# A change to a kernel

A Trainium2 kernel in raw Bass. Each change is traced through the code before it is run; then its result is given, and at the end why.

## The inputs

From the reference program:

~~~python
D_MODEL = 1024
BATCH = 1
SEQ = 256
DEPTH = 2
N_MIXERS = 2
N_META = 16
Q_BLOCK = 128
SB_HEADS = 16
SB_HEAD_DIM = D_MODEL // SB_HEADS
DIFF_HEAD_DIM = 64
DIFF_HEADS = D_MODEL // (2 * DIFF_HEAD_DIM)
ROPE_THETA = 10000.0
D_FF = 2816
N_EXPERTS = 8
TOP_K = 2
D_FF_EXPERT = 3584
NORM_EPS = 1e-6
N_SB = (DEPTH + 1) // 2
N_DIFF = DEPTH // 2
N_DENSE = (DEPTH + 1) // 2
N_MOE = DEPTH // 2
kernel_name = "hybrid_stickbreaking_diffattn_moe"
_drawn_inputs = setup_inputs
def setup_inputs(seed: int = 0) -> dict:
    key = jax.random.key(seed)
    ks = jax.random.split(key, 20)
    f32 = jnp.float32
    def w(k, shape, fan_in):
        return jax.random.normal(k, shape, f32) * (fan_in ** -0.5)
    return {
        "x": jax.random.normal(ks[0], (BATCH, SEQ, D_MODEL), f32),
        "meta_tokens": jax.random.normal(ks[1], (N_META, D_MODEL), f32),
        "norm_gains": 1.0 + 0.05 * jax.random.normal(ks[2], (DEPTH, 2, D_MODEL), f32),
        "sb_w_qkv": w(ks[3], (N_SB, D_MODEL, 3 * D_MODEL), D_MODEL),
        "sb_w_o": w(ks[4], (N_SB, D_MODEL, D_MODEL), D_MODEL),
        "diff_w_qkv": w(ks[5], (N_DIFF, D_MODEL, 3 * D_MODEL), D_MODEL),
        "diff_w_o": w(ks[6], (N_DIFF, D_MODEL, D_MODEL), D_MODEL),
        "diff_subln": 1.0 + 0.05 * jax.random.normal(ks[7], (N_DIFF, 2 * DIFF_HEAD_DIM), f32),
        "diff_lambda_q1": 0.1 * jax.random.normal(ks[8], (N_DIFF, DIFF_HEAD_DIM), f32),
        "diff_lambda_k1": 0.1 * jax.random.normal(ks[9], (N_DIFF, DIFF_HEAD_DIM), f32),
        "diff_lambda_q2": 0.1 * jax.random.normal(ks[10], (N_DIFF, DIFF_HEAD_DIM), f32),
        "diff_lambda_k2": 0.1 * jax.random.normal(ks[11], (N_DIFF, DIFF_HEAD_DIM), f32),
        "ffn_w_gate": w(ks[12], (N_DENSE, D_MODEL, D_FF), D_MODEL),
        "ffn_w_up": w(ks[13], (N_DENSE, D_MODEL, D_FF), D_MODEL),
        "ffn_w_down": w(ks[14], (N_DENSE, D_FF, D_MODEL), D_FF),
        "moe_router": w(ks[15], (N_MOE, D_MODEL, N_EXPERTS), D_MODEL),
        "moe_w_gate": w(ks[16], (N_MOE, N_EXPERTS, D_MODEL, D_FF_EXPERT), D_MODEL),
        "moe_w_up": w(ks[17], (N_MOE, N_EXPERTS, D_MODEL, D_FF_EXPERT), D_MODEL),
        "moe_w_down": w(ks[18], (N_MOE, N_EXPERTS, D_FF_EXPERT, D_MODEL), D_FF_EXPERT),
        "final_norm": 1.0 + 0.05 * jax.random.normal(ks[19], (D_MODEL,), f32),
    }
def setup_inputs(seed=0):
    import zlib
    import numpy as np
    out = dict(_drawn_inputs(seed))
    spreads = {}
    factors = {'diff_lambda_k1': 8.0, 'diff_lambda_q2': 8.0}
    for name, (base, spread) in spreads.items():
        noise = np.random.default_rng([zlib.crc32(name.encode()), seed]).standard_normal(out[name].shape)
        drawn = base * np.exp(spread * noise) if base else spread * noise
        out[name] = __import__('jax').numpy.asarray(drawn.astype(out[name].dtype))
    for name, factor in factors.items():
        out[name] = (out[name] * factor).astype(out[name].dtype)
    return out
~~~

## The kernel

This version passes the check below. Parts that the changes do not touch are left out, as marked.

~~~python
import math
from contextlib import ExitStack
import numpy as np
import concourse.bass as bass
from concourse import mybir
F32 = mybir.dt.float32
F32R = mybir.dt.float32r
I32 = mybir.dt.int32
ALU = mybir.AluOpType
ACT = mybir.ActivationFunctionType
AX_X = mybir.AxisListType.X
P = 128
D = 1024
KD = D // P
META = 16
SEQ = 256
L = META + SEQ
HD = 64
SB_HEADS = D // HD
DIFF_HEADS = D // (2 * HD)
FF = 2816
NF = FF // P
E = 8
FE = 3584
EPS = 1e-6
LAMBDA_INIT = 0.8 - 0.6 * math.exp(-0.3)
SCALE = HD ** -0.5
MASKED = -1e30
CHUNK = 4096
WIDE = CHUNK // KD
HALF = WIDE // P * P
QT = SEQ // P
BANK = 512
KT2 = (2 * P, 0, L - 2 * P)
KT0 = (0, KT2[1] + KT2[2], L)
KT1 = (P, KT0[1] + KT0[2], L - P)
KEY_TILES = (KT0, KT1, KT2)
SCW = KT1[1] + KT1[2]
DIAG = KT2[2] + P
PAIRS = SB_HEADS // 2
SCORES = (2, 4)
PV_BANK, VT_BANK = 6, 7
C_SB_QKV = 0
C_SB_O = PAIRS
C_UP = C_SB_O + 2
N_UP = -(-FF // WIDE)
C_DOWN = C_UP + 2 * N_UP
N_DOWN = -(-NF // 4)
C_D_QKV = C_DOWN + N_DOWN
C_D_O = C_D_QKV + DIFF_HEADS
C_MOE = C_D_O + 2
FC = FE // WIDE
CPU = 3 * FC
PIECES = 2 * CPU
PIECE = CHUNK // 2
RAW_SLOTS, SPLIT_SLOTS = 7, 3
MAX_UNITS = E + 3
STORED = E - 1
SUMS = (4, 7, 5, 6)
O_BANKS = (0, 1, 2, 3, VT_BANK, SCORES[1], SCORES[1] + 1, PV_BANK)
# ... lines 61 to 66 stand in the diff
SILU = "silu_and_others"
SQRT = "sqrt_and_others"
TOKENS0 = (0, P, 2 * P)
TOKENS1 = (0, META, META + P)
def tile_rows(firsts, t):
    return (firsts + (L,))[t + 1] - firsts[t]
def up_tiles(i):
    return min(4, NF - 4 * i)
def constants():
    r = np.arange(P)
    ident = np.eye(P, dtype=np.float32)
    from_here = (r[:, None] >= r[None, :]).astype(np.float32)
    ones = np.ones((P, P), np.float32)
    before = (r[:, None] < r[None, :]).astype(np.float32)
    strict = np.where(r[:, None] < r[None, :], np.float32(0), np.float32(MASKED)).astype(np.float32)
    causal_bias = np.zeros((P, L), np.float32)
    causal_bias[:, L - P:] = np.where(r[None, :] <= r[:, None], 0.0, MASKED)
    inv = (np.float32(10000.0) ** (-np.arange(0, HD, 2, dtype=np.float32) / np.float32(HD))).astype(np.float32)
    ang = np.arange(L, dtype=np.float32)[None, :] * inv[r % HD // 32 * 16 + r % 16][:, None]
    cos = np.cos(ang).astype(np.float32)
    sin = (np.sin(ang) * np.where(r % 32 < 16, -1.0, 1.0)[:, None]).astype(np.float32)
    slots = np.broadcast_to(np.arange(1, P + 1, dtype=np.float32), (P, P))
    numbers = np.broadcast_to(np.arange(E, dtype=np.float32), (P, E))
    earlier = np.arange(E)[None, :] < np.arange(E)[:, None]
    ahead = np.broadcast_to(np.where(earlier, np.float32(-1.2e-38), np.float32(0)).reshape(1, E * E), (P, E * E))
    return {
        "c_base": np.concatenate([ident, ones], 1),
        "c_stick": np.concatenate([-from_here, -ones, ident, strict[:, 0:KT2[2]], strict], 1).astype(np.float32),
        "c_diff": np.concatenate([causal_bias, cos, sin], 1).astype(np.float32),
        "c_route": np.concatenate([before, slots, ahead, numbers], 1).astype(np.float32),
        "c_zero": np.zeros((P, D), np.float32),
    }
def build(nc, x, meta, gains, sb_qkv, sb_o, d_qkv, d_o, subln, lq1, lk1, lq2, lk2,
          ffn_gate, ffn_up, ffn_down, router, moe_gate, moe_up, moe_down, final_norm,
          c_base, c_stick, c_diff, c_route, c_zero, out):
    ctx = ExitStack()
    with ctx:
        def sb(name, shape, dt=F32, where=ctx):
            return where.enter_context(nc.sbuf_tensor(name, shape, dt))
        def sem(name):
            return ctx.enter_context(nc.semaphore(name))
        ps = ctx.enter_context(nc.psum_tensor("ps", [P, 8, BANK], F32))
        raw = sb("raw", [P, 3, CHUNK])
        wh = sb("wh", [P, 2, CHUNK], F32R)
        wl = sb("wl", [P, 2, CHUNK], F32R)
# ... lines 112 to 130 left out
        nd = DIFF_HEADS * SEQ
# ... lines 132 to 134 left out
        def parts(own):
            return (sb("xh", [P, KD * L + P - META], F32R, where=own),
# ... lines 137 to 153 left out
        def layer1(own):
            b = {"q": sb("q1", [P, 2, SEQ], where=own), "k": sb("k1", [P, 2, L], where=own),
                 "oh": sb("oh1", [P, nd], F32R, where=own), "ol": sb("ol1", [P, nd], F32R, where=own),
                 "con": sb("con", [P, 3 * L], where=own), "stat": sb("stat", [P, 2, 16], where=own)}
            for name in ("cos_q", "by_cos_q", "swap_q", "sq", "o"):
                b[name] = sb("head_" + name, [P, SEQ], where=own)
            for name in ("by_cos_k", "swap_k"):
                b[name] = sb("head_" + name, [P, L], where=own)
            b["sin_q"] = sb("head_sin_q", [P, SEQ], where=own)
            for name in ("vT", "v"):
                b[name] = sb("head_" + name, [P, 2, 3 * P], where=own)
            b["wT"] = sb("wT", [P, 3 * P + SEQ], where=own)
            return b
        def experts(own):
# ... lines 168 to 171 left out
            for name, width in (("payT", SEQ), ("gh", KD * P), ("gl", KD * P), ("eah", 2 * BANK), ("eal", 2 * BANK)):
                b[name] = sb(name, [P, width], F32R, where=own)
            for name, shape in (("acc", [P, QT, D]), ("rank", [P, 2, QT, E, E]), ("lgT", [E, SEQ]), ("r", [P, 10, QT, E]),
# ... lines 175 to 180 left out
        xh, xl = phase(parts)
# ... lines 182 to 199 left out
        dve_step, act_step = sem("dve_step"), sem("act_step")
        residual, squared, summed, rooted = sem("residual"), sem("squared"), sem("summed"), sem("rooted")
        square_sum = sem("square_sum")
        rs_ready = sem("rs_ready")
        xh_ready, xl_ready, gained = sem("xh_ready"), sem("xl_ready"), sem("gained")
# ... lines 205 to 214 left out
        by_cos_ready, vT_ev, wh_half = sem("by_cos_ready"), sem("vT_ev"), sem("wh_half")
        tables, rope_done = sem("tables"), sem("rope_done")
        swapped = sem("swapped")
# ... lines 218 to 247 left out
        sources += [by_head[i] for i in range(DIFF_HEADS)] + [cols(d_o[0], i) for i in range(2)]
# ... lines 249 to 267 left out
        def split_free(u, p, first):
            return u * PIECES + C_MOE + (-1 if first and p == 0 else p + 1 - SPLIT_SLOTS)
# ... lines 270 to 282 left out
        def _(sp):
# ... lines 284 to 287 left out
            sp.dma_start(tokens_in[0:META, 2, :], x[0, 2 * P - META:SEQ]).then_inc(x_in, 16)
            sp.wait_ge(vec_in, 96)
            for c, src in enumerate(sources):
# ... lines 291 to 293 left out
                if c in by_three:
                    dst = dst.rearrange("p (k s n) -> p k s n", s=3, n=P)
                    for part_ in range(3):
                        sp.dma_start(dst[:, :, part_], src[part_]).then_inc(raw_landed[c % 3], 16)
                else:
                    dst = dst.rearrange("p (k n) -> p k n", n=src.shape[2])
                    sp.dma_start(dst, src).then_inc(raw_landed[c % 3], 16)
            def load_unit(u, e, first=False):
                for p in range(PIECES):
                    kind, i = unit_chunks[p // 2]
                    if first and p < RAW_SLOTS:
# ... lines 305 to 307 left out
                    src = weights_of[kind][bass.ds(e * (FC * 2 * P) + P * (2 * i + p % 2), P), :]
                    sp.dma_start(raw_piece(p), src).then_inc(piece_landed[p % RAW_SLOTS], 16)
            load_unit(0, 0, first=True)
# ... lines 311 to 318 left out
            def store(t, half):
                s = slice(half * BANK, (half + 1) * BANK)
# ... lines 321 to 400 left out
        def _(act):
# ... lines 402 to 408 left out
            def split_high_half(c, half):
# ... lines 410 to 413 left out
                s = slice(half * size[c] // 2, (half + 1) * size[c] // 2)
# ... lines 415 to 420 left out
            def gained_high(n, k):
                act.activation(xh[:, k * L:(k + 1) * L], hT[:, k, :], ACT.Identity,
                               scale=vecs[:, n * KD + k:n * KD + k + 1]).then_inc(xh_ready, 1)
            def square(n, k):
                act.activation(xn3[:, k, :], hT[:, k, :], ACT.Square).then_inc(squared, 1)
            def root(n):
# ... lines 427 to 429 left out
                act.activation(rs[:], rs[:], ACT.Exp, scale=-0.5).then_inc(rooted, 1)
# ... lines 431 to 438 left out
            for n in (0, 2, 3, 5):
# ... lines 440 to 442 left out
                src = ps[:, n, 0:4 * w].rearrange("p (k t) -> p k t", t=w)
                act.copy(hT[:, 4 * g:4 * g + 4, t * P:t * P + w], src).then_inc(turned_act, 1)
# ... lines 445 to 453 left out
            for k in range(KD):
                square(0, k)
# ... lines 456 to 471 left out
                act.activation(a, ps[:, s0:s0 + 2, 0:SCW], ACT.Abs).then_inc(abs_done, 1)
                act.wait_ge(abs_done, p + 1)
                act.activation(a, a, ACT.Exp, scale=-1.0).then_inc(exp_done, 1)
                act.wait_ge(exp_done, p + 1)
                act.activation(a, a, ACT.Ln, bias=1.0).then_inc(log_done, 1)
            def pair_keep_high(p):
                act.wait_ge(soft_ready, p + 1)
                if p:
                    act.wait_ge(soft_done, p)
                act.copy(b0["keep_h"][:], b0["soft"][:]).then_inc(kh_ready, 1)
            def pair_out_high(p):
                act.wait_ge(pv_done, p + 1)
                act.copy(b0["oh"][:, p * L:(p + 1) * L], ps[:, PV_BANK, 0:L]).then_inc(oh_ready, 1)
            for s in range(1, PAIRS + 2):
                if s >= 2:
                    pair_exponents(s - 2)
                if s <= PAIRS:
                    split_high(s + 1)
                if s >= 2:
                    pair_out_high(s - 2)
                if s <= PAIRS:
                    pair_softplus(s - 1)
                    pair_keep_high(s - 1)
            def residual_tile(n, k):
                act.wait_ge(residual, KD * (n - 1) + k + 1)
                gained_high(n, k)
            for k in range(KD):
                residual_tile(1, k)
                if k == 3:
                    split_high(C_SB_O + 2)
            for k in range(KD):
                square(1, k)
            split_high(C_SB_O + 3)
            root(1)
            for i in range(N_UP):
                for f in range(4 * i, 4 * i + up_tiles(i)):
                    act.wait_ge(g_free, f + 1)
                    act.activation(xn3[:, f % 8, :], xn3[:, f % 8, :], ACT.Silu).then_inc(sil_ready, 1)
                split_high(C_UP + 2 * i + 2)
                for f in range(4 * i, 4 * i + up_tiles(i)):
                    act.wait_ge(prod_ready, f + 1)
                    act.copy(bf["ah"][:, f, :], xn3[:, f % 8, :]).then_inc(ah_ready, 1)
                split_high(C_UP + 2 * i + 3)
            act.preload_act_table_set(LOG_EXP)
            for i in range(N_DOWN):
# ... lines 517 to 523 stand in the diff
                act.wait_ge(sub_sum, n + 1)
                a_step(act.activation(b1["sq"][:], ps[:, DO_BANK, SEQ:2 * SEQ], ACT.Ln, bias=eps[:, 0:1], scale=1.0 / (2 * HD)))
                act.activation(b1["sq"][:], b1["sq"][:], ACT.Exp, scale=-0.5).then_inc(sub_root, 1)
            def head_out_high(n):
                act.wait_ge(sub_ready, n + 1)
                act.copy(b1["oh"][:, n * SEQ:(n + 1) * SEQ], b1["o"][:]).then_inc(oh_ready, 1)
            def head_weights(n):
                act.wait_ge(wt_done, n + 1)
                if n:
                    act.wait_ge(do_done, n)
                wT = b1["wT"]
                act.copy(wT[:, 0:3 * P], ps[:, WT_BANK, 0:3 * P]).then_inc(wt_ev, 1)
                ends = wT[0:META, 3 * P:].rearrange("p (a b) -> p a b", b=P)
                act.copy(ends, ps[0:META, TURN_BANK:WT_BANK + 1, 3 * P:]).then_inc(wt_ev, 1)
            def head_exponents(n):
                act.wait_ge(max_ready, n + 1)
                st = b1["stat"][:, n % 2, :]
                for j in range(4):
                    w = SHORT if j < 2 else L
                    pr = probs[:, n % 2, j, 0:w]
                    act.activation(pr, pr, ACT.Exp, bias=st[:, 4 + j:5 + j],
                                   accum_out=st[:, 8 + j:9 + j]).then_inc(probs_ready, 1)
            def head_scale(n):
                act.wait_ge(part_ready, n + 1)
                st = b1["stat"][:, n % 2, :]
                for t in range(2):
                    p1 = probs[:, n % 2, 2 * t, 0:SHORT if t == 0 else L]
                    act.mul(p1, p1, st[:, 8 + 2 * t:9 + 2 * t]).then_inc(scaled_ready, 1)
            def head_out(n):
                act.wait_ge(do_done, n + 1)
                if n:
                    act.wait_ge(ol_ready, KD + n)
                act.copy(b1["o"][:], ps[:, DO_BANK, 0:SEQ]).then_inc(do_ev, 1)
                act.activation(b1["sq"][:], ps[:, DO_BANK, 0:SEQ], ACT.Square).then_inc(do_ev, 1)
            def head_values(n):
                act.wait_ge(v_turned, PAIRS + n + 1)
                if n >= 2:
                    act.wait_ge(do_done, n - 1)
                act.copy(b1["v"][:, n % 2, :], ps[:, TURN_BANK, 0:3 * P]).then_inc(v_ev, 1)
            for s in range(DIFF_HEADS + 3):
                if s >= 3:
                    head_norm(s - 3)
                if 1 <= s <= DIFF_HEADS:
                    split_high_half(C_D_QKV + s + 1, 0)
                if s >= 3:
                    head_out_high(s - 3)
                if 1 <= s <= DIFF_HEADS:
                    split_high_half(C_D_QKV + s + 1, 1)
                if 2 <= s <= DIFF_HEADS + 1:
                    head_weights(s - 2)
                if 1 <= s <= DIFF_HEADS:
# ... lines 575 to 577 left out
                if 2 <= s <= DIFF_HEADS + 1:
                    head_out(s - 2)
                if 1 <= s <= DIFF_HEADS:
# ... lines 581 to 592 left out
            def unit_split(u, p, first=False):
                act.wait_ge(piece_landed[p % RAW_SLOTS], u * (16 * PIECES // RAW_SLOTS) + 16 * (p // RAW_SLOTS + 1))
                act.wait_ge(wh_used, split_free(u, p, first))
                act.wait_ge(wl_ready, split_free(u, p, first))
# ... lines 597 to 599 left out
            unit_split(0, 0, first=True)
# ... lines 601 to 607 left out
            act.copy(bm["lgT"][:], ps[0:E, 7, 0:SEQ]).then_inc(lgT_ev, 1)
# ... lines 609 to 611 left out
            act.activation(small[:, 16:18], small[:, 16:18], ACT.Exp, scale=-0.5).then_inc(rooted, 1)
# ... lines 613 to 617 left out
            def gathered_high(k):
                for h in range(2):
                    act.wait_ge(gathered, k * 2 + h - 1)
                    s = slice(h * BANK, (h + 1) * BANK)
# ... lines 622 to 638 left out
            def unit_body(u, scatter, first=False):
# ... lines 640 to 642 left out
                for j, (kind, i) in enumerate(unit_chunks):
# ... lines 644 to 656 left out
                    if kind == "d" and i + 1 < FC:
                        if scatter and i + 1 == 3:
                            act.wait_ge(payT_done, u + 1)
                            act.copy(bm["payT"][:], ps[:, 7, 0:SEQ]).then_inc(payT_ev, 1)
                        if not scatter and i + 1 == FC - 1:
                            gathered_high(u + 2)
                    if first and j < 2:
                        scale_tokens(2 * j)
                        scale_tokens(2 * j + 1)
            unit_body(0, False, first=True)
# ... lines 667 to 714 left out
        def _(dve):
# ... lines 716 to 727 left out
            def gained_low(n, k):
                dve.wait_ge(xh_ready, KD * n + k + 1)
                s = slice(k * L, (k + 1) * L)
                dve.scalar_tensor_tensor(out=xl[:, s], in0=hT[:, k, :], scalar=vecs[:, n * KD + k:n * KD + k + 1],
                                         in1=raw_f(xh[:, s]), op0=ALU.mult, op1=ALU.subtract).then_inc(xl_ready, 1)
# ... lines 733 to 737 left out
            def polish(n):
                dve.wait_ge(rooted, n + 1)
# ... lines 740 to 755 left out
            for n in (1, 4):
                dve.wait_ge(turned, n + 1)
                src = ps[:, n, :].rearrange("p (k t) -> p k t", t=P)
                dve.tensor_copy(hT[:, 4 * (n // 3):4 * (n // 3) + 4, P:2 * P], src).then_inc(turned_dve, 1)
# ... lines 760 to 802 left out
            def pair_out_low(p):
                dve.wait_ge(oh_ready, p + 1)
                s = slice(p * L, (p + 1) * L)
                dve.tensor_tensor(b0["ol"][:, s], ps[:, PV_BANK, 0:L], raw_f(b0["oh"][:, s]), ALU.subtract).then_inc(ol_ready, 1)
            def split_low_half(c, half):
# ... lines 808 to 811 left out
                s = slice(half * size[c] // 2, (half + 1) * size[c] // 2)
# ... lines 813 to 850 left out
                        dve.wait_ge(al_ready, f - 7)
                    dve.tensor_tensor(xn3[:, f % 8, :], ps[:, f % 4, 0:L], rs[:], ALU.mult).then_inc(g_free, 1)
                split_low(C_UP + 2 * i + 2)
                for f in range(4 * i, 4 * i + up_tiles(i)):
                    dve.wait_ge(sil_ready, f + 1)
                    dve.tensor_tensor(xn3[:, f % 8, :], xn3[:, f % 8, :], rs[:], ALU.mult).then_inc(sil_scaled, 1)
                for f in range(4 * i, 4 * i + up_tiles(i)):
                    await_tile(dve, u_done, 3 * i, C_UP + 2 * i + 1, f - 4 * i, up_tiles(i))
                    dve.wait_ge(sil_scaled, f + 1)
                    dve.tensor_tensor(xn3[:, f % 8, :], xn3[:, f % 8, :], ps[:, 4 + f % 4, 0:L],
                                      ALU.mult).then_inc(prod_ready, 1)
                    if f > 4 * i:
                        feed_low(f - 1)
                feed_low(f)
                split_low(C_UP + 2 * i + 3)
            for i in range(N_DOWN):
                if i == N_DOWN - 1:
                    split_low(C_DOWN + i + 1)
                    for n in range(KD):
                        await_tile(dve, add_done, 6, C_DOWN + i, n, KD)
                        add_tile(n, n)
                        if n:
                            gained_low(2, n - 1)
                    gained_low(2, KD - 1)
                    sum_squares(2)
                    dve.memset(b1["vT"][:, :, L:], 0.0).then_inc(pads, 1)
                    split_low(C_DOWN + i + 2)
                if i < N_DOWN - 2:
                    split_low(C_DOWN + i + 2)
            polish(2)
            dve.wait_ge(diff_in, 16)
            dve.scalar_tensor_tensor(out=b1["cos_q"][:], in0=cos[:, META:L], scalar=SCALE, in1=rs[:, META:L],
                                     op0=ALU.mult, op1=ALU.mult).then_inc(tables, 1)
            dve.scalar_tensor_tensor(out=b1["sin_q"][:], in0=sin[:, META:L], scalar=SCALE, in1=rs[:, META:L],
                                     op0=ALU.mult, op1=ALU.mult).then_inc(tables, 1)
            dve.wait_ge(tables, 2)
            dve.tensor_tensor(cos, cos, rs[:], ALU.mult).then_inc(tables, 1)
            dve.tensor_tensor(sin, sin, rs[:], ALU.mult).then_inc(tables, 1)
            dve.wait_ge(tables, 4)
            def head_vT(s):
                dve.wait_ge(w_used, C_D_QKV + s + 1)
                if s >= 2:
                    dve.wait_ge(v_turned, PAIRS + s - 1)
                dve.tensor_tensor(b1["vT"][:, s % 2, 0:L], ps[:, DV_BANK, 0:L], rs[:], ALU.mult).then_inc(vT_ev, 1)
            partner = [lane ^ 16 for lane in range(32)]
# ... lines 896 to 902 stand in the diff
                dve.wait_ge(swapped, 2 * s + k + 1)
                if s >= 2:
                    dve.wait_ge(ds_done, 2 * s - 2)
                step(dve.tensor_tensor(dst, swap[:], sin if k else b1["sin_q"][:], ALU.mult))
                dve.wait_ge(by_cos_ready, 2 * s + k + 1)
                dve.tensor_tensor(dst, dst, by_cos[:], ALU.add).then_inc(rope_done, 1)
            def head_norm(n):
                dve.wait_ge(sub_root, n + 1)
                dve.scalar_tensor_tensor(out=b1["o"][:], in0=b1["o"][:], scalar=gsub[:, 0:1], in1=b1["sq"][:],
                                         op0=ALU.mult, op1=ALU.mult).then_inc(sub_ready, 1)
            def head_out_low(n):
                s = slice(n * SEQ, (n + 1) * SEQ)
                dve.wait_ge(oh_ready, KD + n + 1)
                dve.tensor_tensor(b1["ol"][:, s], b1["o"][:], raw_f(b1["oh"][:, s]), ALU.subtract).then_inc(ol_ready, 1)
            def head_max(n):
                st = b1["stat"][:, n % 2, :]
                if n >= 2:
                    dve.wait_ge(wt_done, n - 1)
                for comp in range(2):
                    dve.wait_ge(ds_done, 2 * n + comp + 1)
                    for t in range(2):
                        j, c0, w = 2 * t + comp, t * SHORT, SHORT if t == 0 else L
                        ins = dve.tensor_tensor_reduce(probs[:, n % 2, j, 0:w], ps[:, D_SCORES + comp, c0:c0 + w],
                                                       causal[:, L - w:L], 1.0, -3e38, ALU.add, ALU.max, st[:, j:j + 1])
                    ins.then_inc(ds_free, 1)
                dve.wait_ge(ds_free, 2 * n + 2)
                dve.tensor_scalar(st[:, 4:8], st[:, 0:4], -1.0, None, ALU.mult).then_inc(max_ready, 1)
            def head_mix(n):
                st = b1["stat"][:, n % 2, :]
                dve.wait_ge(probs_ready, 4 * n + 4)
                step(dve.reciprocal(st[:, 8:12], st[:, 8:12]))
                dve.tensor_scalar(st[:, 12:14], st[:, 9:12:2], neg_lam[:, 0:1], None, ALU.mult).then_inc(part_ready, 1)
                for t in range(2):
                    w = SHORT if t == 0 else L
                    p1, p2 = probs[:, n % 2, 2 * t, 0:w], probs[:, n % 2, 2 * t + 1, 0:w]
                    dve.wait_ge(scaled_ready, 2 * n + t + 1)
                    dve.scalar_tensor_tensor(out=p1, in0=p2, scalar=st[:, 12 + t:13 + t], in1=p1,
                                             op0=ALU.mult, op1=ALU.add).then_inc(mix_ready, 1)
            for s in range(DIFF_HEADS + 3):
                if 1 <= s <= DIFF_HEADS:
                    head_vT(s - 1)
                if s >= 3:
                    head_norm(s - 3)
                if 1 <= s <= DIFF_HEADS:
                    dve.wait_ge(wh_half, s)
# ... lines 948 to 950 left out
                if 1 <= s <= DIFF_HEADS:
# ... lines 952 to 954 left out
                if s < DIFF_HEADS and s != 1:
                    head_rotate(s, 0)
                if 1 <= s <= DIFF_HEADS:
                    split_low_half(C_D_QKV + s + 1, 1)
                if s < DIFF_HEADS:
                    head_rotate(s, 1)
                if 1 <= s <= DIFF_HEADS:
# ... lines 962 to 975 left out
            def unit_split(u, p, first=False):
                dve.wait_ge(wh_ready, u * PIECES + C_MOE + p + 1)
                dve.wait_ge(w_used, split_free(u, p, first))
# ... lines 979 to 983 left out
            unit_split(0, 0, first=True)
# ... lines 985 to 992 left out
            step(dve.tensor_copy(lg, ps[:, 7, SEQ:SEQ + QT * E].rearrange("p (t e) -> p t e", e=E)))
# ... lines 994 to 999 left out
            dve.wait_ge(rooted, 4)
# ... lines 1001 to 1027 left out
            def gathered_low(k, halves=(0, 1)):
                for h in halves:
                    s = slice(h * BANK, (h + 1) * BANK)
# ... lines 1031 to 1085 left out
            def unit_body(u, scatter, first=False):
# ... lines 1087 to 1090 left out
                for j, (kind, i) in enumerate(unit_chunks):
# ... lines 1092 to 1107 left out
                    if first and j < 2:
                        save_tokens(2 + j)
                    if first and j == 2:
                        count_units()
                    if first and j == 4:
                        list_units()
                    if first and j == 6:
                        share()
                    if first and j == 8:
                        list_gates()
            unit_body(0, False, first=True)
# ... lines 1119 to 1136 left out
            def finish_out(t, half):
                s = slice(half * BANK, (half + 1) * BANK)
# ... lines 1139 to 1154 left out
        def _(pe):
            def chunk_products(c, tiles, k_tiles, ncols, outp, highs, lows, tile_free, last_done,
                               await_k=None, after_high=None, first=True, last=True):
                high, low = wh[:, c % 2, :], wl[:, c % 2, :]
                pe.wait_ge(wh_ready, c + 1)
                for m in range(tiles):
                    tile_free(m)
                    for k in range(k_tiles):
                        if await_k and m == 0:
                            await_k(k)
                        w = high[:, k * ncols + m * P:k * ncols + (m + 1) * P]
                        pe.matmul(outp(m), w, highs(k), start=first and k == 0, stop=False, skip_group_check=True)
# ... lines 1167 to 1172 left out
                for m in range(tiles):
# ... lines 1174 to 1179 left out
                    elif m == tiles - 1:
# ... lines 1181 to 1197 left out
            def part(x_, s, stride):
                return lambda k: x_[:, k * stride + s.start:k * stride + s.stop]
            pe.wait_ge(pads, 3)
            def pair_tile(s, tile):
                high, low, bank = wh[:, s % 2, :], wl[:, s % 2, :], tile % 2
# ... lines 1203 to 1207 left out
                elif tile == 2:
                    pe.wait_ge(tile_ev, 3 * s + 1)
                elif s:
                    pe.wait_ge(tile_ev, 3 * s - 1)
                for k in range(KD):
                    if s == 0 and tile == 0:
                        pe.wait_ge(xl_ready, k + 1)
                    w = high[:, k * n + tile * P:k * n + (tile + 1) * P]
                    pe.matmul(ps[:, bank, 0:L], w, xh[:, k * L:(k + 1) * L], start=(k == 0), stop=False)
# ... lines 1217 to 1221 left out
                for k in range(KD):
                    w = low[:, k * n + tile * P:k * n + (tile + 1) * P]
                    ins = pe.matmul(ps[:, bank, 0:L], w, xh[:, k * L:(k + 1) * L], start=False, stop=(k == KD - 1))
                ins.then_inc(w_used if tile == 2 else tile_done, 1)
            def pair_scores(p):
# ... lines 1227 to 1238 left out
                for first, col, width in KEY_TILES:
                    for j in range(2):
                        rows_ = slice(HD * j, HD * j + HD)
                        ins = pe.matmul(ps[:, s0 + j, col:col + width], b0["k"][rows_, p % 2, first:first + P],
                                        b0["q"][rows_, p % 2, first:L], start=False, stop=False, skip_group_check=True)
# ... lines 1244 to 1269 left out
            def pair_out(p):
# ... lines 1271 to 1274 left out
                for t, (first, col, width) in enumerate(KEY_TILES):
                    for j in range(2):
                        rows_ = slice(HD * j, HD * j + HD)
                        ins = pe.matmul(ps[rows_, PV_BANK, first:L], b0["v"][:, p % 2, t * P + HD * j:t * P + HD * j + HD],
                                        b0["att"][:, j, col:col + width], start=(t == 0), stop=(t == 2),
# ... lines 1280 to 1298 left out
            def out_part(n, k0, k1):
                c = C_SB_O + n // 4
                high, low, bank = wh[:, c % 2, :], wl[:, c % 2, :], O_BANKS[n]
                for k in range(k0, k1):
                    s = slice(k * WIDE + n % 4 * P, k * WIDE + n % 4 * P + P)
                    t = slice(k * L, (k + 1) * L)
                    pe.matmul(ps[:, bank, 0:L], high[:, s], b0["oh"][:, t], start=(k == 0), stop=False, skip_group_check=True)
                    ins = pe.matmul(ps[:, bank, 0:L], high[:, s], b0["ol"][:, t], start=False, stop=False,
# ... lines 1307 to 1339 left out
                out_part(n, 0, PAIRS)
            for i in range(N_UP):
                for kind in range(2):
                    c = C_UP + 2 * i + kind
                    def tile_free(m):
                        f = 4 * i + m
                        if f >= 4:
                            pe.wait_ge(prod_ready if kind else g_free, f - 3)
                        elif kind == 0:
                            pe.wait_ge(residual, 5 + f)
                        elif f == 3:
                            pe.wait_ge(rooted, 2)
                    def after_high(m):
                        if c == C_UP and m == 3:
                            norm_sum(1)
                    chunk_products(c, up_tiles(i), KD, up_tiles(i) * P, lambda m: ps[:, 4 * kind + m, 0:L],
                                   part(xh, slice(0, L), L), part(xl, slice(0, L), L), tile_free,
                                   u_done if kind else g_done, await_k=gained_parts(1) if c == C_UP else None,
                                   after_high=after_high)
            for i in range(N_DOWN - 1):
                def split_k(k):
                    pe.wait_ge(al_ready, 4 * i + k + 1)
                def tile_free(m):
                    if i == 0 and m == 4:
                        pe.wait_ge(prod_ready, NF)
                chunk_products(C_DOWN + i, KD, up_tiles(i), D, lambda m: ps[:, m, 0:L],
                               lambda k: bf["ah"][:, 4 * i + k, :], lambda k: bf["al"][:, 4 * i + k, :], tile_free,
                               None, await_k=split_k, first=(i == 0), last=False)
            c = C_DOWN + N_DOWN - 1
            high, low = wh[:, c % 2, :], wl[:, c % 2, :]
            pe.wait_ge(wh_ready, c + 1)
            pe.wait_ge(wl_ready, c + 1)
            pe.wait_ge(al_ready, NF)
            for m in range(KD):
                for k in range(NF - 4 * (N_DOWN - 1)):
                    s, f = slice(k * D + m * P, k * D + (m + 1) * P), 4 * (N_DOWN - 1) + k
                    pe.matmul(ps[:, m, 0:L], high[:, s], bf["ah"][:, f, :], start=False, stop=False, skip_group_check=True)
                    ins = pe.matmul(ps[:, m, 0:L], high[:, s], bf["al"][:, f, :], start=False, stop=False,
                                    skip_group_check=True)
                    if m == KD - 1 and f == NF - 1:
                        ins.then_inc(wh_used, 1)
                    ins = pe.matmul(ps[:, m, 0:L], low[:, s], bf["ah"][:, f, :], start=False, stop=(f == NF - 1),
                                    skip_group_check=True)
                tile_signal(ins, add_done, m, KD)
            def head_tile(s, tile):
# ... lines 1385 to 1411 stand in the diff
                if tile == 0:
                    pe.wait_ge(wl_ready, c + 1)
                for k in range(KD):
                    w, x_ = low[:, k * n + tile * P:k * n + (tile + 1) * P], slice(k * L + first, (k + 1) * L)
                    ins = pe.matmul(out_, w, xh[:, x_], start=False, stop=(k == KD - 1))
                ins.then_inc(w_used if tile == 2 else tile_done, 1)
            def head_scores(n):
                pe.wait_ge(rope_done, 2 * n + 2)
                if n:
                    pe.wait_ge(ds_free, 2 * n)
                for t in range(2):
                    c0, w = t * SHORT, SHORT if t == 0 else L
                    for comp in range(2):
                        rows_ = slice(HD * comp, HD * comp + HD)
                        ins = pe.matmul(ps[:, D_SCORES + comp, c0:c0 + w], b1["q"][rows_, n % 2, t * P:(t + 1) * P],
                                        b1["k"][rows_, n % 2, 0:w], start=True, stop=True)
                        if t:
                            ins.then_inc(ds_done, 1)
            def head_turn(n):
                pe.wait_ge(vT_ev, n + 1)
                if n == 0:
                    pe.wait_ge(pads, 4)
                else:
                    pe.wait_ge(v_ev, PAIRS + n)
                for t in range(3):
                    ins = pe.transpose(ps[:, TURN_BANK, t * P:(t + 1) * P], b1["vT"][:, n % 2, t * P:(t + 1) * P], ident)
                ins.then_inc(v_turned, 1)
            def head_weights(n):
                pe.wait_ge(mix_ready, 2 * n + 2)
                pe.wait_ge(v_ev, PAIRS + n + 1)
                if n:
                    pe.wait_ge(wt_ev, 2 * n)
                pr = probs[:, n % 2]
                pe.transpose(ps[:, WT_BANK, 0:P], pr[:, 0, 0:P], ident)
                pe.transpose(ps[:, WT_BANK, P:2 * P], pr[:, 2, 0:P], ident)
                pe.transpose(ps[:, WT_BANK, 2 * P:3 * P], pr[:, 2, P:2 * P], ident)
                pe.transpose(ps[0:META, TURN_BANK, 3 * P:], pr[:, 0, P:SHORT], ident)
                pe.transpose(ps[0:META, WT_BANK, 3 * P:], pr[:, 2, 2 * P:L], ident).then_inc(wt_done, 1)
            def head_out(n):
                wT, v = b1["wT"], b1["v"][:, n % 2, :]
                pe.wait_ge(wt_ev, 2 * n + 2)
                pe.wait_ge(v_ev, PAIRS + n + 1)
                if n:
                    pe.wait_ge(do_ev, 2 * n)
                    pe.wait_ge(sub_root, n)
                out_ = ps[:, DO_BANK, 0:SEQ]
                pe.matmul(out_, v[:, 0:P], wT[:, 0:2 * P], start=True, stop=False, skip_group_check=True)
                pe.matmul(out_[:, P:], v[:, P:2 * P], wT[:, 2 * P:3 * P], start=False, stop=False, skip_group_check=True)
                pe.matmul(out_[:, 0:P], v[0:META, P:2 * P], wT[0:META, 3 * P:4 * P], start=False, stop=False,
                          skip_group_check=True)
                pe.matmul(out_[:, P:], v[0:META, 2 * P:], wT[0:META, 4 * P:], start=False, stop=True,
                          skip_group_check=True).then_inc(do_done, 1)
            def head_sum(n):
                pe.wait_ge(do_ev, 2 * n + 2)
                if n:
                    pe.wait_ge(sub_root, n)
                pe.matmul(ps[:, DO_BANK, SEQ:2 * SEQ], ones, b1["sq"][:], start=True, stop=True).then_inc(sub_sum, 1)
            def d_out_part(n, k0, k1):
                c = C_D_O + n // 4
                high, low = wh[:, c % 2, :], wl[:, c % 2, :]
                out_ = ps[:, D_O_BANKS[n], n % 2 * SEQ:(n % 2 + 1) * SEQ]
                for k in range(k0, k1):
                    s = slice(k * WIDE + n % 4 * P, k * WIDE + n % 4 * P + P)
                    t = slice(k * SEQ, (k + 1) * SEQ)
                    pe.matmul(out_, high[:, s], b1["oh"][:, t], start=(k == 0 and n % 2 == 0), stop=False, skip_group_check=True)
                    ins = pe.matmul(out_, high[:, s], b1["ol"][:, t], start=False, stop=False, skip_group_check=True)
                    if k == KD - 1 and n % 4 == 3:
                        ins.then_inc(wh_used, 1)
                    ins = pe.matmul(out_, low[:, s], b1["oh"][:, t], start=False, stop=(k == KD - 1), skip_group_check=True)
                if k1 == KD:
                    tile_signal(ins, add_done, n % 4, 4)
            for s in range(DIFF_HEADS):
                head_tile(s, 0)
                if s >= 2:
                    head_scores(s - 1)
                    head_turn(s - 1)
                    head_weights(s - 2)
                head_tile(s, 1)
                if s == 0:
                    norm_sum(2)
                if s == 1:
                    head_scores(0)
                    head_turn(0)
                if s >= 2:
                    head_out(s - 2)
                head_tile(s, 2)
                if s >= 2:
                    head_sum(s - 2)
# ... lines 1500 to 1506 stand in the diff
            head_turn(last)
            head_weights(last - 1)
            d_out_part(1, 0, last - 2)
            head_out(last - 1)
            d_out_part(2, 0, last - 2)
            head_sum(last - 1)
            d_out_part(3, 0, last - 2)
            head_weights(last)
            pe.wait_ge(wh_ready, C_D_O + 2)
            pe.wait_ge(wl_ready, C_D_O + 2)
            d_out_part(4, 0, last - 2)
            head_out(last)
            d_out_part(5, 0, last - 2)
            head_sum(last)
            pe.wait_ge(ol_ready, KD + last)
            for n in range(6):
                d_out_part(n, last - 2, last)
            pe.wait_ge(ds_free, 2 * DIFF_HEADS)
            d_out_part(6, 0, last)
            pe.wait_ge(ol_ready, KD + DIFF_HEADS)
            for n in range(6):
                d_out_part(n, last, DIFF_HEADS)
            d_out_part(6, last, DIFF_HEADS)
            def turn_back(n):
                src = hT if n < 4 else xn3
                t, half = n % 2, n % 4 // 2
                for k in range(4 * half, 4 * half + 4):
                    ins = pe.transpose(ps[:, BACKS[n], k % 4 * P:(k % 4 + 1) * P],
                                       src[:, k, META + t * P:META + (t + 1) * P], ident)
                ins.then_inc(back_done, 1)
            pe.wait_ge(residual, 2 * KD + 4)
            turn_back(0)
            turn_back(1)
            d_out_part(7, 0, DIFF_HEADS)
            pe.wait_ge(route_in, 32)
            for k in range(KD):
                if k == 6:
                    pe.wait_ge(residual, 3 * KD)
                    turn_back(2)
                    turn_back(3)
                pe.wait_ge(gained, k + 1)
                ins = pe.matmul(ps[0:E, 7, 0:SEQ], wr[:, k, :], xn3[:, k, META:L], start=(k == 0), stop=(k == KD - 1))
            ins.then_inc(logit_done, 1)
            turn_back(4)
            pe.wait_ge(lgT_ev, 1)
            for t in range(QT):
                ins = pe.transpose(ps[:, 7, SEQ + t * E:SEQ + (t + 1) * E], bm["lgT"][:, t * P:(t + 1) * P], ident[0:E, 0:E])
# ... lines 1554 to 1586 left out
            def unit_body(u, scatter, first=False):
                gh, gl = bm["gh"], bm["gl"]
                def up(i, kind):
# ... lines 1590 to 1592 left out
                    for p in (2 * at[kind, i], 2 * at[kind, i] + 1):
                        high, low, k0 = split_piece(wh, p), split_piece(wl, p), p % 2 * (KD // 2)
# ... lines 1595 to 1597 left out
                        for k in range(KD // 2):
                            w, s = high[:, k * WIDE:(k + 1) * WIDE], slice((k0 + k) * P, (k0 + k + 1) * P)
# ... lines 1600 to 1603 left out
                        for k in range(KD // 2):
                            s = slice((k0 + k) * P, (k0 + k + 1) * P)
# ... lines 1606 to 1608 left out
                def down(i, pieces):
# ... lines 1610 to 1613 left out
                    for p in (2 * at["d", i] + piece for piece in pieces):
                        high, low, k0 = split_piece(wh, p), split_piece(wl, p), p % 2 * 2
                        pe.wait_ge(wh_ready, u * PIECES + C_MOE + p + 1)
                        for k in range(2):
                            s = slice((k0 + k) * P, (k0 + k + 1) * P)
                            for h in range(2):
                                w = high[:, k * D + h * BANK:k * D + (h + 1) * BANK]
# ... lines 1621 to 1624 left out
                        for k in range(2):
                            s = slice((k0 + k) * P, (k0 + k + 1) * P)
# ... lines 1627 to 1631 left out
                def last_down(half):
                    ah, al = half_of(bm["eah"], FC - 1), half_of(bm["eal"], FC - 1)
                    pe.wait_ge(eal_ready, u * FC + FC)
                    for p in (2 * at["d", FC - 1], 2 * at["d", FC - 1] + 1):
                        high, low, k0 = split_piece(wh, p), split_piece(wl, p), p % 2 * 2
                        pe.wait_ge(wh_ready, u * PIECES + C_MOE + p + 1)
                        for k in range(2):
                            s = slice((k0 + k) * P, (k0 + k + 1) * P)
                            w = high[:, k * D + half * BANK:k * D + (half + 1) * BANK]
# ... lines 1641 to 1645 left out
                        for k in range(2):
                            s = slice((k0 + k) * P, (k0 + k + 1) * P)
# ... lines 1648 to 1653 left out
                def turn(i):
# ... lines 1655 to 1657 left out
                    elif scatter:
                        pe.wait_ge(acc_done, u * 4 + 1)
                    elif first:
                        pe.wait_ge(acc_ev, 4)
                    for k in range(4):
                        s = slice(k * P, (k + 1) * P)
# ... lines 1664 to 1699 left out
            unit_body(0, False, first=True)
# ... lines 1701 to 1714 left out
def by_piece(name, w):
    if name in ("moe_w_gate", "moe_w_up"):
        w = w.reshape(E, 2, KD // 2, P, FC, WIDE).transpose(0, 4, 1, 3, 2, 5)
    elif name == "moe_w_down":
        w = w.reshape(E, FC, 2, WIDE // P // 2, P, D).transpose(0, 1, 2, 4, 3, 5)
    elif name == "diff_w_qkv":
# ... lines 1721 to 1725 left out
def kernel(**inputs):
# ... lines 1727 to 1734 left out
    args.append(nc.dram_tensor("out", (1, SEQ, D), F32, kind="ExternalOutput").ap())
# ... lines 1736 to 1738 left out
~~~

## The check

Each version is built for the chip and then run in the instruction-level simulator with its race detector on. The run must end, and the outputs must be finite and agree with the reference within bounds. A version can fail by a data race, a semaphore race, a deadlock, NaN or inf, wrong values, a read of memory that it has not written, or a refusal by the build. The simulator fills memory that was never written with NaN and refuses most reads of bytes that still belong to an earlier tile. The race detector takes semaphore waits and drains, with what follows from them, as order. Queue order serves between TensorE's matmuls and transposes, except in the row-tile case below; on another engine it does not order a compute instruction's write after an earlier compute instruction's read, whatever the distance. It also counts as data races, when nothing orders them, two engines on one PSUM bank and 32-partition quadrant, reads included; two matmuls from different row tiles of one tiling mode into one bank and quadrant; and two Pool instructions in which different Q7 cores both read or both write the same 16 partitions, the cores being counted from each operand's start partition. A wait on an engine's compute instruction covers its earlier compute instructions. Most reads of SBUF or PSUM bytes last written under another tensor's name are refused, padding included.

## Change 1, to the kernel above

~~~diff
--- before.py
+++ after.py
@@ -61,6 +61,10 @@
 BACKS = (0, 1, 4, 3, 5, 6, 2, 0)
 D_SCORES, DV_BANK, TURN_BANK, WT_BANK, DO_BANK = 2, 4, 5, 6, 7
 D_O_BANKS = (0, 0, 1, 1, DV_BANK, DV_BANK, D_SCORES, D_SCORES)
+def head_bank(s, tile):
+    if tile == 2:
+        return DV_BANK
+    return (WT_BANK, DO_BANK)[tile] if s == 1 else tile
 SHORT = P + META
 PLACES = SEQ + 2 * E
 LOG_EXP = "natural_log_exp_and_others"
@@ -517,7 +521,9 @@
                 if i == N_DOWN - 1:
                     for k in range(KD):
                         residual_tile(2, k)
-                    for k in range(KD):
+                        if k % 2:
+                            square(2, k - 1)
+                    for k in range(1, KD, 2):
                         square(2, k)
                 split_high(C_DOWN + i + 2)
             def head_norm(n):
@@ -896,7 +902,7 @@
             def head_rotate(s, k):
                 dst = b1["k" if k else "q"][:, s % 2, :]
                 swap, by_cos = (b1["swap_k"], b1["by_cos_k"]) if k else (b1["swap_q"], b1["by_cos_q"])
-                src = ps[:, 1, 0:L] if k else ps[:, 0, 0:SEQ]
+                src = ps[:, head_bank(s, k), 0:L if k else SEQ]
                 dve.wait_ge(tile_done, 2 * PAIRS + 2 * s + k + 1)
                 dve.stream_shuffle(swap[:], src, partner).then_inc(swapped, 1)
                 dve.tensor_tensor(by_cos[:], src, cos if k else b1["cos_q"][:], ALU.mult).then_inc(by_cos_ready, 1)
@@ -1385,27 +1391,31 @@
                 c = C_D_QKV + s
                 high, low, n = wh[:, c % 2, :], wl[:, c % 2, :], 3 * P
                 first, width = (META, SEQ) if tile == 0 else (0, L)
-                out_ = ps[:, (0, 1, DV_BANK)[tile], 0:width]
+                out_ = ps[:, head_bank(s, tile), 0:width]
                 if tile == 0:
                     pe.wait_ge(wh_ready, c + 1)
                     if s == 0:
                         pe.wait_ge(residual, KD + 1)
-                    else:
-                        pe.wait_ge(swapped, 2 * s - 1)
-                        pe.wait_ge(by_cos_ready, 2 * s - 1)
                 elif tile == 1:
                     if s == 0:
                         pe.wait_ge(residual, 2 * KD)
-                    else:
-                        pe.wait_ge(swapped, 2 * s)
-                        pe.wait_ge(by_cos_ready, 2 * s)
+                    elif s == 1:
+                        pe.wait_ge(rooted, 3)
                 elif s:
                     pe.wait_ge(vT_ev, s)
+                if s >= 2 and tile < 2:
+                    pe.wait_ge(swapped, 2 * s - 3 + tile if s == 2 else 2 * s - 1 + tile)
+                    pe.wait_ge(by_cos_ready, 2 * s - 3 + tile if s == 2 else 2 * s - 1 + tile)
+                if s == 0 and tile == 0:
+                    for k in range(KD):
+                        pe.wait_ge(xh_ready, 2 * KD + k + 1)
+                        pe.matmul(out_, high[:, k * n:k * n + P], xh[:, k * L + first:(k + 1) * L], start=(k == 0), stop=False)
                 for k in range(KD):
+                    w, x_ = high[:, k * n + tile * P:k * n + (tile + 1) * P], slice(k * L + first, (k + 1) * L)
                     if s == 0 and tile == 0:
                         pe.wait_ge(xl_ready, 2 * KD + k + 1)
-                    w, x_ = high[:, k * n + tile * P:k * n + (tile + 1) * P], slice(k * L + first, (k + 1) * L)
-                    pe.matmul(out_, w, xh[:, x_], start=(k == 0), stop=False)
+                    else:
+                        pe.matmul(out_, w, xh[:, x_], start=(k == 0), stop=False)
                     ins = pe.matmul(out_, w, xl[:, x_], start=False, stop=False)
                 if tile == 2:
                     ins.then_inc(wh_used, 1)
@@ -1500,7 +1510,8 @@
             last = DIFF_HEADS - 1
             pe.wait_ge(wh_ready, C_D_O + 1)
             pe.wait_ge(wl_ready, C_D_O + 1)
-            pe.wait_ge(vT_ev, DIFF_HEADS)
+            pe.wait_ge(swapped, 2 * DIFF_HEADS)
+            pe.wait_ge(by_cos_ready, 2 * DIFF_HEADS)
             pe.wait_ge(ol_ready, KD + last - 2)
             d_out_part(0, 0, last - 2)
             head_scores(last)
~~~

### Trace

1. The diff, hunk by hunk.
 - `head_bank(s, tile)`: tile 2 uses bank 4; tiles 0 and 1 use banks 6 and 7 when `s == 1`, otherwise banks 0 and 1.
 - ACT, last down chunk: `square(2, k)` is issued in the order 0, 2, 4, 6, 1, 3, 5, 7, the even ones between `residual_tile` calls. Touches `xn3`, `squared`.
 - DVE `head_rotate`: `src` follows `head_bank`, width 256 or 272.
 - PE `head_tile`: new output bank. At s = 1 the `swapped`/`by_cos_ready` waits go, and tile 1 waits `rooted` 3. At s = 2 the waits are 1 and 2; from s = 3 they are 2s-1+tile. For s = 0, tile 0, all high-by-`xh` products run first behind `xh_ready`.
 - PE tail: `vT_ev` 8 is replaced by `swapped` 16 and `by_cos_ready` 16.

2. Do writer and reader name the same bank? PE writes `ps[:, head_bank(s, tile), 0:width]`, and DVE reads `ps[:, head_bank(s, k), 0:L if k else SEQ]`, which parses as `0:(L if k else SEQ)`. For s = 0, 1, 2, 7 the banks are (0,1), (6,7), (0,1), (0,1). `tile_done` at 2*PAIRS+2s+k+1 still follows the PE order of tiles 0 and 1. They agree.

3. Are banks 6 and 7 free at s = 1? The down products wrote them as m = 6 and 7, and DVE's `add_tile` reads them. PE waits `residual` 2*KD = 16 at s = 0 tile 1, so all eight tiles are consumed. `SUMS = (4, 7, 5, 6)`, taken with the `rooted` 2 wait before bank 7 in the up loop, indicates bank 5 for `norm_sum(2)`, away from both. Tile 1 waits `rooted` 3 besides. Each first matmul has `start=(k == 0)`; the Trainium skill's PSUM page says that clears the bits of the whole bank in the written quadrants, so stale partial sums are overwritten.

4. Who next writes banks 6 and 7, while DVE may still read head 1? At s = 2 PE runs `head_tile(2, 0)` in bank 0, then `head_scores(1)` with `pe.wait_ge(rope_done, 2 * n + 2)` = 4. The fourth increment sits on the add of `head_rotate(1, 1)`, behind DVE's own waits for `swapped` 4 and `by_cos_ready` 4. Only then does `head_weights(0)` write bank 6 and `head_out(0)` bank 7. Both reads of each bank are therefore finished.

5. Banks 0 and 1 at s = 2: the last readers are `head_rotate(0, 0)` and `(0, 1)`, which raise both counters to 1 and 2. The new wait gives 2*2-3+0 = 1 and 2*2-3+1 = 2. At s = 3 the readers belong to head 2, counts 5 and 6, and the formula gives 5 and 6. At s = 7 it gives 13 and 14, matching head 6. All right.

6. What did the removed waits at s = 1 also cover? Tile 2 still has `elif s: pe.wait_ge(vT_ev, s)` for bank 4, `head_scores(0)` has `rope_done` 2, and `head_turn(0)` has `vT_ev` 1, which follows `polish(2)` and therefore ACT's read of the sums. On DVE, `by_cos_q` is overwritten by head 1 after head 0's add read it. DVE's wait on `swapped` 2 inside `head_rotate(0, 1)` covers that earlier add. For `by_cos_k`, the wait on `swapped` 3 in `head_rotate(1, 0)` does the same. The placement of `head_rotate(1, 0)` is in left-out lines, but its wait values put it between those calls.

7. Can `rooted` 3 close a cycle? The call of `root(2)` is left out. In the passing code `head_tile(1, 0)` waited for `swapped` 1, which follows `polish(2)` and `rooted` 3. Hence `root(2)` never needed any PE work past s = 0, and the new wait demands no more. The s = 2 waits are weaker than the old ones.

8. First tile of head 0: PE waits `residual` 9 so bank 0 has been read, then `xh_ready` 17 to 24. `gained_high` increments once per k and norm, so 2*KD+k+1 is the right count. The low half follows `xl_ready` 17 to 24. The first loop contains the only start, at k = 0, and the second loop skips the repeated high product through `else`. For each k, high·xh, high·xl and later low·xh occur exactly once, with `w` and `x_` defined before use. The slice `high[:, k * n:k * n + P]` equals tile 0's. ACT's x-high production depends on `residual` from `add_tile`, whose products PE has already issued, so no cycle.

9. Squares moved early: `square(2, 0)` now runs after `residual` 10 instead of 16. Old readers of `xn3[:, 0]` are DVE's low splits and ACT's own `ah` copy. PE waits `al_ready` NF before the last down products; `add_done` and `residual` descend from that, so both readers are ordered before the overwrite. Its input `hT[:, 0]` is covered by `residual` 9. For k = 7, `square(2, 6)` follows, then 1, 3, 5, 7: eight increments, none twice.

10. Does `sum_squares(2)` accept the new order? Its body is left out. A wait on the full count 24 accepts any order; per-slice waits would not. `gained_low(2, 7)` orders only squares issued before `gained_high(2, 7)`. Printed lines do not decide it and no fault is charged.

11. Tail: `d_out_part(0, ...)` and `(1, ...)` write bank 0, and 2 and 3 write bank 1, last read by `head_rotate(7, ·)`, counts 15 and 16. The new waits cover both. Bank 4 is first written by `d_out_part(4, ...)`, after `head_turn(last)` waited for `vT_ev` 8, so the removed wait is replaced in time. `oh`/`ol` blocks 0 to 4 are covered by `ol_ready` 13. Can `swapped` 16 be reached? DVE needs `tile_done` for head 7 and `ds_done` 12, both already issued by PE, and the old `vT_ev` 8 lay later still on DVE. Reachable.

12. Weighing: every bank move has its closing wait, and the product set is unchanged. The riskiest new access is DVE's read of head 1 in banks 6 and 7 against `head_weights(0)` and `head_out(0)`. `pe.wait_ge(rope_done, 2 * n + 2)` in `head_scores(1)` closes it. The remaining doubt is the unseen consumer of the reordered squares. The forecast is that the version passes.

Verdict before the run: it passes the check (chance of passing: 86 in 100).

### Result

The version passed the check. It also gave the right result on a Trainium2 chip.

## Why change 1 passed

A near version failed with a data race:

~~~text
PsumBankConflict: PSUM bank conflict (core 0): PE WRITE(ps) and the earlier Activation READ(ps) both use PSUM bank 7, partitions 0-31, and nothing orders them: the earlier instruction is Activation instruction #190 and engine PE is only synchronized with Activation instructions through #189.
Prior Instruction I-1382 : ACT Activation wait:S[summed]>=3 out=[dt.float32@var_set:[[272, 128], [1, 272]]] in=[dt.float32@ps_set+3584:[[4096, 128], [1, 272]], dt.float32@eps_set:[[1, 128], [1, 1]], 0.0009765625, 0] func=ActivationFunctionType.Identity  update:S[act_step]++1
[cut]
~~~

From that version to this one:

~~~diff
--- before.py
+++ after.py
@@ -1400,4 +1400,6 @@
                     if s == 0:
                         pe.wait_ge(residual, 2 * KD)
+                    elif s == 1:
+                        pe.wait_ge(rooted, 3)
                 elif s:
                     pe.wait_ge(vT_ev, s)
~~~

The easiest place to break is the first write of head 1's tile 1. `head_bank` moves it to `DO_BANK`, bank 7, and the diff removes the waits on `swapped` 2 and `by_cos_ready` 2. In the passing kernel those waits came after `polish(2)`, whose `dve.wait_ge(rooted, n + 1)` needs 3, so ACT had already finished with the norm sum.

The new `elif s == 1: pe.wait_ge(rooted, 3)` restores that order directly. `rooted` is incremented by the last ACT instruction of `root(2)`, and a wait on an engine's compute instruction covers its earlier compute instructions.

The near version differs only in lacking this line. Its message names a PE write and Activation #190: an Identity with `summed` >= 3, reading `ps_set+3584` at width 272. 3584 / 512 = 7, so the read is of bank 7, and PE was ordered only through #189. That is the third norm's sum being read. The matmul is not named, but PE's first write of bank 7 after `norm_sum(2)` is the s = 1, tile 1 write, and the added wait stands just before it.

`residual` 16 does not help, because it covers DVE's reads of the down products and not this ACT read. The rule is the checker's bank-and-quadrant rule. The Trainium skill's PSUM page makes the same overlap a real collision on the chip.

The trace in hindsight. The forecast was right, but its main reason was not the real one. Step 3 is false where it says "indicates bank 5 for `norm_sum(2)`, away from both". The message puts the read waiting on `summed` 3 in bank 7, the bank of head 1's tile 1. The same step quotes `rooted` 3 only as "besides", though that line closes the race. Step 12 names "DVE's read of head 1 in banks 6 and 7" as riskiest; the run shows the ACT read of bank 7 was the exposed one. Step 7 correctly shows that the wait closes no cycle. The bodies of `norm_sum` and `sum_squares` are left out, so step 3 rested on a guess. Step 10's doubt about the order of the squares is settled for the check by the pass.

To carry over. When a PSUM tile is moved to another bank and its old waits are dropped, list the last readers of that bank on every engine, norm sums included, and find the wait that orders each one. Where the bank of a sum is in unseen lines, treat the wait on its reader as essential.
